# A change to a kernel

A Trainium2 kernel in raw Bass. Each change is traced through the code before it is run; then its result is given, and at the end why.

## The inputs

From the reference program:

~~~python
D_MODEL = 1024
BATCH = 1
SEQ = 1024
DEPTH = 1
SSM_WIDTH = 512
SSM_GROUP = 16
SSM_GROUPS = SSM_WIDTH // SSM_GROUP
SSM_STATE = 64
STEP_MIN = 0.001
STEP_MAX = 0.1
RET_HEADS = 4
RET_DK = 128
RET_DV = 256
RET_QK_WIDTH = RET_HEADS * RET_DK
RET_V_WIDTH = RET_HEADS * RET_DV
RET_CHUNK = 128
ROPE_BASE = 10000.0
D_FF = 4 * D_MODEL
EPS = 1e-6
IN_WIDTH = SSM_WIDTH + 2 * RET_QK_WIDTH + 2 * RET_V_WIDTH + 2 * D_MODEL
IN_SPLITS = (
    SSM_WIDTH,
    SSM_WIDTH + RET_QK_WIDTH,
    SSM_WIDTH + 2 * RET_QK_WIDTH,
    SSM_WIDTH + 2 * RET_QK_WIDTH + RET_V_WIDTH,
    SSM_WIDTH + 2 * RET_QK_WIDTH + 2 * RET_V_WIDTH,
    SSM_WIDTH + 2 * RET_QK_WIDTH + 2 * RET_V_WIDTH + D_MODEL,
)
kernel_name = "hybrid_s5_retention_gated_trunk"
_drawn_inputs = setup_inputs
def setup_inputs(seed: int = 0) -> dict:
    key = jax.random.key(seed)
    ks = jax.random.split(key, 24)
    f32 = jnp.float32
    nrm = lambda k, shape, scale: jax.random.normal(k, shape, f32) * scale
    G, P, C = SSM_GROUPS, SSM_STATE, SSM_GROUP
    x = jax.random.normal(ks[0], (BATCH, SEQ, D_MODEL), f32)
    w_in = nrm(ks[1], (DEPTH, D_MODEL, IN_WIDTH), D_MODEL ** -0.5)
    lam_re = -0.5 + nrm(ks[2], (DEPTH, G, P), 0.01)
    lam_im = math.pi * jnp.broadcast_to(jnp.arange(P, dtype=f32), (DEPTH, G, P)) + nrm(ks[3], (DEPTH, G, P), 0.01)
    b_re = nrm(ks[4], (DEPTH, G, P, C), (2.0 * C) ** -0.5)
    b_im = nrm(ks[5], (DEPTH, G, P, C), (2.0 * C) ** -0.5)
    c_re = nrm(ks[6], (DEPTH, G, C, P), (2.0 * P) ** -0.5)
    c_im = nrm(ks[7], (DEPTH, G, C, P), (2.0 * P) ** -0.5)
    d_skip = nrm(ks[8], (DEPTH, SSM_WIDTH), 1.0)
    log_step = jax.random.uniform(ks[9], (DEPTH, G), f32, math.log(STEP_MIN), math.log(STEP_MAX))
    w_glu = nrm(ks[10], (DEPTH, SSM_WIDTH, SSM_WIDTH), SSM_WIDTH ** -0.5)
    b_glu = nrm(ks[11], (DEPTH, SSM_WIDTH), 0.01)
    w_proj_ssm = nrm(ks[12], (DEPTH, SSM_WIDTH, D_MODEL), SSM_WIDTH ** -0.5)
    w_proj_ret = nrm(ks[13], (DEPTH, RET_V_WIDTH, D_MODEL), RET_V_WIDTH ** -0.5)
    w_out = nrm(ks[14], (DEPTH, D_MODEL, D_MODEL), D_MODEL ** -0.5)
    norm_mix = 1.0 + nrm(ks[15], (DEPTH, D_MODEL), 0.02)
    norm_mlp = 1.0 + nrm(ks[16], (DEPTH, D_MODEL), 0.02)
    w_up = nrm(ks[17], (DEPTH, D_MODEL, D_FF), D_MODEL ** -0.5)
    w_down = nrm(ks[18], (DEPTH, D_FF, D_MODEL), D_FF ** -0.5)
    norm_final = 1.0 + nrm(ks[19], (D_MODEL,), 0.02)
    return {"x": x, "w_in": w_in, "lam_re": lam_re, "lam_im": lam_im,
            "b_re": b_re, "b_im": b_im, "c_re": c_re, "c_im": c_im,
            "d_skip": d_skip, "log_step": log_step, "w_glu": w_glu, "b_glu": b_glu,
            "w_proj_ssm": w_proj_ssm, "w_proj_ret": w_proj_ret, "w_out": w_out,
            "norm_mix": norm_mix, "norm_mlp": norm_mlp, "w_up": w_up, "w_down": w_down,
            "norm_final": norm_final}
def setup_inputs(seed=0):
    import zlib
    import numpy as np
    out = dict(_drawn_inputs(seed))
    spreads = {}
    factors = {'lam_re': 64.0,
     'lam_im': 37.744,
     'b_re': 52.496,
     'b_im': 53.168,
     'c_re': 53.048,
     'c_im': 53.04,
     'log_step': 38.336,
     'b_glu': 45.957,
     'norm_mix': 3.938,
     'norm_mlp': 3.286,
     'norm_final': 8.182}
    for name, (base, spread) in spreads.items():
        noise = np.random.default_rng([zlib.crc32(name.encode()), seed]).standard_normal(out[name].shape)
        drawn = base * np.exp(spread * noise) if base else spread * noise
        out[name] = __import__('jax').numpy.asarray(drawn.astype(out[name].dtype))
    for name, factor in factors.items():
        out[name] = (out[name] * factor).astype(out[name].dtype)
    return out
~~~

## The kernel

This version passes the check below. Parts that the changes do not touch are left out, as marked.

~~~python
from contextlib import ExitStack
import concourse.bass as bass
from concourse import mybir
F32 = mybir.dt.float32
F32R = mybir.dt.float32r
BF16 = mybir.dt.bfloat16
I32 = mybir.dt.int32
ALU = mybir.AluOpType
ACT = mybir.ActivationFunctionType
P = 128
SEQ = 1024
D = 1024
KT = D // P
NCH = SEQ // P
HALF = 512
FF = 4096
FB = 256
N_FB = FF // FB
N_PLAIN = 2
N_WIN = N_FB - N_PLAIN
FT = FB // P
KH = KT // 2
# ... lines 23 to 25 left out
NT = SEQ // T
# ... lines 27 to 30 left out
HEADS, DK, DV = 4, 128, 256
# ... lines 32 to 38 left out
LD_U, LD_GATE, LD_GLU, LD_PA, LD_RET, LD_PB, LD_OUT, LD_MLP = 0, 4, 20, 22, 26, 50, 58, 66
GR_U, GR_GATE, GR_GLU, GR_PA, GR_RET, GR_PB, GR_OUT, GR_MLP = 0, 1, 5, 6, 8, 16, 18, 20
OUT_U, OUT_GATE, OUT_GLU, OUT_PA, OUT_RET, OUT_PB, OUT_OUT, OUT_MLP = 0, 8, 40, 48, 64, 128, 144, 160
PLAIN_OUT = 20
OUT_WIN = OUT_MLP + PLAIN_OUT * N_PLAIN
SP_Z, SP_Y, SP_YA, SP_YB, SP_M, SP_Z2, SP_HID = 0, 16, 20, 28, 36, 52, 68
# ... lines 45 to 65 left out
        self.eng, self.sem, self.n, self.off, self.mark = eng, sem, 0, 0, 0
# ... lines 67 to 76 left out
def build(nc, t):
    with ExitStack() as ctx:
        def sb(name, shape, dt=F32, where=ctx):
            return where.enter_context(nc.sbuf_tensor(name, shape, dt))
        def sem(name):
            return ctx.enter_context(nc.semaphore(name))
# ... lines 83 to 85 left out
        stage = sb("stage", [P, 2, 2 * HALF])
# ... lines 87 to 89 left out
        with ExitStack() as r:
            with ExitStack() as q:
                pw_hi = sb("pw_hi", [P, KT, FB], F32R, q)
                pw_lo = sb("pw_lo", [P, KT, FB], F32R, q)
# ... lines 94 to 99 left out
            with ExitStack() as q:
                s3_hi = sb("s3_hi", [P, KH, HALF], F32R, q)
                s3_lo = sb("s3_lo", [P, KH, HALF], F32R, q)
                s2_hi = sb("s2_hi", [P, KH, HALF], F32R, q)
                s2_lo = sb("s2_lo", [P, KH, HALF], F32R, q)
# ... lines 105 to 107 left out
            s3_sum = sb("s3_sum", [P, KH, HALF], F32, r)
# ... lines 109 to 111 left out
            s2_sum = sb("s2_sum", [P, KH, HALF], F32, r)
# ... lines 113 to 118 left out
        with ExitStack() as r:
            h_res = sb("h_res", [P, NCH, D], F32, r)
            hid_hi = sb("hid_hi", [P, FT, SEQ], F32R, r)
            dw_hi = sb("dw_hi", [P, 2, FT, HALF], F32R, r)
            dw_lo = sb("dw_lo", [P, 2, FT, HALF], F32R, r)
# ... lines 124 to 164 left out
            can = sb("can", [P, QP, T + 1, CH], F32, r)
# ... lines 166 to 202 left out
        with ExitStack() as r:
# ... lines 204 to 210 left out
            with ExitStack() as q:
                tmp = sb("tmp", [P, 3, HALF], F32, q)
                relu = tmp
# ... lines 214 to 230 left out
        raw = [sem(f"raw{i}") for i in range(2)]
        raw_qkv = [sem(f"raw_qkv{i}") for i in range(2)]
        hi_pool = sem("hi_pool")
        w_ready = sem("w_ready")
        out_ready = sem("out_ready")
# ... lines 236 to 283 left out
        merged = sem("merged")
        xr_in = [sem(f"xr_in{i}") for i in range(NCH)]
        h_ss = sem("h_ss")
        z2_scaled = sem("z2_scaled")
        z2_turned = sem("z2_turned")
        squared = sem("squared")
        s_raw = sem("s_raw")
        s_cast = sem("s_cast")
        s_done = sem("s_done")
        pool_step = sem("pool_step")
        t_ready = sem("t_ready")
        dn_ready = sem("dn_ready")
        prod = sem("prod")
# ... lines 297 to 302 stand in the diff
        f_rstd = sem("f_rstd")
        f_scaled = sem("f_scaled")
        f_done_pool = sem("f_done_pool")
        stored = sem("stored")
        nf = stage[:, 0, :]
        block = ctx.enter_context(nc.Block())
        @block.sync
        def _(sp):
            def load(n, src, k=2, waits=None):
                s = n % 2 if waits is None else waits[1]
                if waits is not None:
                    sp.wait_ge(w_ready, waits[0])
                elif n >= 2:
                    sp.wait_ge(w_ready, n - 1)
                sp.dma_start(stage[:, s, :].rearrange("p (k c) -> p k c", k=k), src).then_inc(raw[s], 16)
            w_in = t["w_in"][0].rearrange("(k p) c -> p k c", p=P)
            nmix_row = t["norm_mix"]
            sp.dma_start(x_in[:, 0, :], x_rows[:, 0, :]).then_inc(x_ready[0], 16)
            sp.dma_start(x_in[:, 1, :], x_rows[:, 1, :]).then_inc(x_ready[1], 16)
            sp.dma_start(nmix[:], bass.AP(tensor=nmix_row.tensor, offset=0, ap=[[0, P], [1, D]])).then_inc(const_in, 16)
            sp.dma_start(ident[:], t["ident"]).then_inc(ident_in, 16)
            for c in range(2, NCH):
                sp.dma_start(x_in[:, c, :], x_rows[:, c, :]).then_inc(x_ready[c], 16)
                if c in (3, 4):
                    load(c - 3, w_in[:, 2 * (c - 3):2 * (c - 3) + 2, 0:HALF])
            halves = [slice(gp * STATE, (gp + 1) * STATE) for gp in range(2)]
            ls = t["log_step"]
            for gp, rows in enumerate(halves):
                sp.dma_start(coef[rows, 2, :], bass.AP(tensor=ls.tensor, offset=gp, ap=[[0, STATE], [2, PAIRS]]),
                             allow_slow_non_contiguous=True).then_inc(lam_in, 16)
                for i, name in enumerate(("lam_re", "lam_im")):
                    sp.dma_start(coef[rows, i, :], t[name][0, gp::2, :].rearrange("g p -> p g"),
                                 allow_slow_non_contiguous=True).then_inc(lam_in, 16)
            for i in range(2, 4):
                load(i, w_in[:, 2 * i:2 * i + 2, 0:HALF])
            for gp, rows in enumerate(halves):
                for ri, name in enumerate(("b_re", "b_im")):
                    sp.dma_start(b_raw[rows, ri, :, :], t[name][0, gp::2, :, :].rearrange("g p c -> p g c"))\
                      .then_inc(par_in, 16)
                for ri, name in enumerate(("c_re", "c_im")):
                    sp.dma_start(c_raw[:, ri, :, gp * STATE:(gp + 1) * STATE],
                                 t[name][0].rearrange("(m g) c p -> (g c) m p", m=MT)).then_inc(par_in, 16)
            sp.dma_start(dskip[:], t["d_skip"].rearrange("a (m p) -> p (a m)", p=P), allow_slow_non_contiguous=True).then_inc(par_in, 16)
            sp.dma_start(bglu[:], t["b_glu"].rearrange("a (m p) -> p (a m)", p=P), allow_slow_non_contiguous=True).then_inc(par_in, 16)
            with sp.Fori(0, MT) as b:
                for i in range(4):
                    n = LD_GATE + i
                    load(n, w_in[:, 4 * (i % 2):4 * (i % 2) + 4,
# ... lines 351 to 353 left out
            for i in range(2):
                load(LD_GLU + i, w_glu[:, 2 * i:2 * i + 2, :])
            w_pa = t["w_proj_ssm"][0].rearrange("(k p) c -> p k c", p=P)
            for j in range(2):
                for i in range(2):
                    load(LD_PA + 2 * j + i, w_pa[:, 2 * i:2 * i + 2, j * HALF:(j + 1) * HALF])
            with sp.Fori(0, HEADS) as h:
                for i in range(2):
                    n = LD_RET + i
                    load(n, w_in[:, 4 * i:4 * i + 4, bass.ds(COL_G + h * DV, DV)], k=4,
                         waits=(h * 6 + (n - 1), n % 2))
                for i in range(4):
                    n = LD_RET + 2 + i
                    sp.wait_ge(w_ready, h * 6 + (n - 1))
                    dst = stage[:, n % 2, :].rearrange("p (k c) -> p k c", k=2)
                    for d0, c0, w in ((0, COL_Q, DK), (DK, COL_K, DK), (2 * DK, COL_V, DV)):
                        sp.dma_start(dst[:, :, d0:d0 + w], w_in[:, 2 * i:2 * i + 2, bass.ds(c0 + h * w, w)])\
                          .then_inc(raw_qkv[n % 2], 16)
            w_pb = t["w_proj_ret"][0].rearrange("(k p) c -> p k c", p=P)
            w_o = t["w_out"][0].rearrange("(k p) c -> p k c", p=P)
            for base, w in ((LD_PB, w_pb), (LD_OUT, w_o)):
                for j in range(2):
                    for i in range(4):
                        load(base + 4 * j + i, w[:, 2 * i:2 * i + 2, j * HALF:(j + 1) * HALF])
            w_up = t["w_up"][0].rearrange("(k p) c -> p k c", p=P)
            w_dn = t["w_down"][0].rearrange("(k p) c -> p k c", p=P)
            for f in range(N_PLAIN):
                for i in range(2):
                    load(LD_MLP + 4 * f + i, w_up[:, KH * i:KH * i + KH, f * FB:(f + 1) * FB], k=KH)
                for j in range(2):
                    load(LD_MLP + 4 * f + 2 + j, w_dn[:, FT * f:FT * f + FT, j * HALF:(j + 1) * HALF])
            def load_block(g, first):
                for i in range(2):
                    if first:
                        sp.wait_ge(w_ready, LD_MLP + 4 * N_PLAIN - 1 + i)
                    else:
                        sp.wait_ge(dn_ready, g * 2 + (i - 1))
                    sp.dma_start(stage[:, i, :].rearrange("p (k c) -> p k c", k=KH),
                                 w_up[:, KH * i:KH * i + KH, bass.ds(g * FB + N_PLAIN * FB, FB)]).then_inc(raw[i], 16)
                for j in range(2):
                    sp.wait_ge(t_ready, g * 7 + (4 if j == 0 else 7))
                    sp.dma_start(stage[:, j, :].rearrange("p (k c) -> p k c", k=FT),
                                 w_dn[:, bass.ds(g * FT + N_PLAIN * FT, FT), j * HALF:(j + 1) * HALF])\
                      .then_inc(raw[j], 16)
            load_block(0, True)
            with sp.Fori(1, N_WIN) as g:
                load_block(g, False)
            sp.wait_ge(dn_ready, 2 * N_WIN)
            nfin = t["norm_final"]
            sp.dma_start(nf, bass.AP(tensor=nfin.tensor, offset=0, ap=[[0, P], [1, D]])).then_inc(nf_in, 16)
            for p, c in enumerate(DOWN_ORDER):
                if p % 2 == 0 or p == NCH - 1:
                    sp.wait_ge(f_done, (p + 1) // 2 + 1)
                else:
                    sp.wait_ge(f_done_pool, p // 2 + 1)
                sp.dma_start(out_rows[:, c, :], h_res[:, c, :]).then_inc(stored, 16)
            sp.wait_ge(stored, 16 * NCH)
        @block.gpsimd
        def _(pool):
            def split(ready, count, s, slot, u0, n_done, freed=None, quiet=None):
                if freed is not None:
                    pool.wait_ge(out_ready, freed)
# ... lines 416 to 420 left out
                nc.gpsimd.tensor_copy(dst_hi, stage[:, s, :]).then_inc(hi_pool, 1)
# ... lines 422 to 424 left out
                nc.gpsimd.tensor_tensor(dst_lo, stage[:, s, :], dst_hi.bitcast(F32), ALU.subtract)\
                  .then_inc(w_ready, 1)
            def cast(ready, count, s, slot, u0, freed=None):
                if freed is not None:
                    pool.wait_ge(out_ready, freed)
# ... lines 430 to 432 left out
                nc.gpsimd.tensor_copy(dst_hi, stage[:, s, :]).then_inc(hi_pool, 1)
            def regular(n, gr, i, seen, freed, quiet=None):
                split(raw[n % 2], 16 * (seen + 1), n % 2, gr % 2, 2 * i, n + 1, freed=freed if i == 0 else None,
# ... lines 436 to 438 left out
            with pool.Fori(0, MT) as b:
                for i in range(4):
                    n = LD_GATE + i
                    freed = b * 8 + (OUT_GATE - 4 if i < 2 else OUT_GATE)
                    cast(raw[n % 2], b * 32 + 16 * (n // 2 + 1), n % 2, (GR_GATE + i // 2) % 2, 2 * (i % 2),
                         freed=freed if i % 2 == 0 else None)
            pool.wait_ge(w_ready, LD_GLU)
# ... lines 446 to 451 left out
            with pool.Fori(0, HEADS) as h:
                for i in range(2):
                    n = LD_RET + i
                    cast(raw[n % 2], h * 16 + 16 * (LD_RET // 2 + 1), n % 2, GR_RET % 2, 2 * i,
                         freed=h * 16 + (OUT_RET - 8) if i == 0 else None)
                for i in range(4):
                    n = LD_RET + 2 + i
                    cast(raw_qkv[n % 2], h * 96 + 48 * (i // 2 + 1), n % 2, (GR_RET + 1) % 2, 2 * i,
                         freed=h * 16 + OUT_RET if i == 0 else None)
            g_slot = LD_RET // 2 + HEADS
            for i in range(4):
                n = LD_PB + i
                cast(raw[n % 2], 16 * (g_slot + i // 2 + 1), n % 2, GR_PB % 2, 2 * i, freed=OUT_PB - 8 if i == 0 else None)
            pool.wait_ge(lo_done, SP_YB + KT)
            for base, gr in ((LD_PB, GR_PB), (LD_OUT, GR_OUT)):
                for j in range(1 if base == LD_PB else 0, 2):
                    for i in range(4):
                        n = base + 4 * j + i
                        regular(n, gr + j, i, g_slot + (n - LD_PB) // 2, OUT_PB + 8 * (gr + j - GR_PB) - 8)
            def plain_split(n, dst_hi, dst_lo, done):
                s = n % 2
                pool.wait_ge(raw[s], 16 * (g_slot + (n - LD_PB) // 2 + 1))
                nc.gpsimd.tensor_copy(dst_hi, stage[:, s, :]).then_inc(hi_pool, 1)
                pool.wait_ge(hi_pool, done)
                nc.gpsimd.tensor_tensor(dst_lo, stage[:, s, :], dst_hi.bitcast(F32), ALU.subtract)\
# ... lines 477 to 492 stand in the diff
                b11, b12 = up[0][:, :, 0:P], up[0][:, :, P:2 * P]
                b21, b22 = up[1][:, :, 0:P], up[1][:, :, P:2 * P]
                seen = g_slot + (LD_MLP - LD_PB) // 2 + 2 * N_PLAIN
                def piece(i, src):
                    slot = i % 3
                    pool.sem_inc(tick_pool, 1)
                    pc.link(nc.gpsimd.tensor_copy(t_hi[:, slot, :, :], src))
                    nc.gpsimd.tensor_tensor(t_lo[:, slot, :, :], src, t_hi[:, slot, :, :].bitcast(F32), ALU.subtract)\
                      .then_inc(t_ready, 1)
                pool.wait_ge(raw[0], g * 32 + 16 * (seen + 1))
                pool.wait_ge(raw[1], g * 32 + 16 * (seen + 1))
                pc.link(nc.gpsimd.tensor_tensor(b12, b12, b11, ALU.subtract))
                if first:
                    pool.wait_ge(out_ready, OUT_MLP + PLAIN_OUT * (N_PLAIN - 1) + 4)
                pc.link(nc.gpsimd.tensor_tensor(t_sum[:], b22, b12, ALU.subtract))
# ... lines 508 to 512 left out
                pc.link(nc.gpsimd.tensor_tensor(b11, t_sum[:], b11, ALU.subtract))
                piece(2, b11)
                pool.wait_ge(t_ready, g * 7 + 2)
                pc.link(nc.gpsimd.tensor_tensor(t_sum[:], b21, t_sum[:], ALU.subtract))
# ... lines 517 to 535 left out
        def _(pe):
            def three(out, s_hi, s_lo, m_hi_, m_lo_, first, last):
                nc.tensor.matmul(out, s_hi, m_hi_, start=first, stop=False)
                nc.tensor.matmul(out, s_hi, m_lo_, start=False, stop=False)
# ... lines 540 to 542 left out
            def features(n, slot, units, col, a_hi, a_lo, half, w_wait=None):
                if n >= 4:
                    wait_bank(n)
                for k in range(units):
                    if w_wait is not None and k % 2 == 0:
                        pe.wait_ge(w_ready, w_wait + k // 2)
# ... lines 549 to 551 left out
                mm.then_inc(out_ready, 1)
                return mm
            def quad(n0, slot, units, a_hi, a_lo, half, w_wait, a_wait=None, hooks={}):
                for k in range(units):
                    if k % 2 == 0:
                        pe.wait_ge(w_ready, w_wait + k // 2)
                    if a_wait is not None:
                        pe.wait_ge(lo_done, a_wait + k)
                    for m in range(4):
                        if k == 0 and n0 >= 4:
                            wait_bank(n0 + m)
                        mm = three(acc[:, (n0 + m) % 4, :], w_hi[:, slot, k, m * P:(m + 1) * P],
                                   w_lo[:, slot, k, m * P:(m + 1) * P], a_hi[:, k, half * HALF:(half + 1) * HALF],
                                   a_lo[:, k, half * HALF:(half + 1) * HALF], k == 0, k == units - 1)
                        if k == units - 1:
                            mm.then_inc(out_ready, 1)
# ... lines 568 to 595 left out
            def batch(b, steps):
                def gate(o):
# ... lines 598 to 603 left out
                    for k in range(KT):
                        if o % 4 == 0 and k % 4 == 0:
                            pe.wait_ge(w_ready, b * 4 + (LD_GATE + o // 4 * 2 + k // 4 + 1))
# ... lines 607 to 609 left out
                    mm.then_inc(out_ready, 1)
# ... lines 611 to 683 left out
            def g_part(h, c, k):
# ... lines 685 to 687 left out
                if c == 0 and k % 4 == 0:
                    pe.wait_ge(w_ready, h * 6 + (LD_RET + k // 4 + 1))
                mm = three(acc[:, n % 4, 0:DV], z_hi[:, k, c * P:(c + 1) * P], z_lo[:, k, c * P:(c + 1) * P],
                           wg_hi[:, k, :], wg_lo[:, k, :], k == 0, k == KT - 1)
                if k == KT - 1:
                    mm.then_inc(out_ready, 1)
            def qkv_part(h, c, k):
# ... lines 695 to 697 left out
                if c == 0 and k % 2 == 0:
                    pe.wait_ge(w_ready, h * 6 + (LD_RET + 2 + k // 2 + 1))
                mm = three(acc[:, n % 4, :], z_hi[:, k, c * P:(c + 1) * P], z_lo[:, k, c * P:(c + 1) * P],
                           w_hi[:, sq, k, :], w_lo[:, sq, k, :], k == 0, k == KT - 1)
                if k == KT - 1:
                    mm.then_inc(out_ready, 1)
            def pb_quad(k):
                slot = GR_PB % 2
                pe.wait_ge(lo_done, SP_YB + k + 1)
                if k % 2 == 0:
                    pe.wait_ge(w_ready, LD_PB + k // 2 + 1)
                for o in range(4):
# ... lines 710 to 715 left out
                    if k == KT - 1:
                        mm.then_inc(out_ready, 1)
# ... lines 718 to 778 left out
            with pe.Fori(0, HEADS - 1) as h:
                head(h, True)
            head(HEADS - 1, False)
            for j in range(2):
                for d in range(4):
                    for half in range(2):
# ... lines 785 to 789 left out
                        for k in range(KT):
                            if d == 0 and half == 0 and k % 2 == 0:
                                pe.wait_ge(w_ready, LD_PB + 4 * j + k // 2 + 1)
# ... lines 793 to 795 left out
                        mm.then_inc(out_ready, 1)
# ... lines 797 to 807 left out
            for j in range(2):
                for c in range(NCH):
# ... lines 810 to 812 left out
                    for k in range(KT):
                        if n == OUT_OUT:
                            pe.wait_ge(lo_done, SP_M + 2 * k + 2)
                        if c == 0 and k % 2 == 0:
                            pe.wait_ge(w_ready, LD_OUT + 4 * j + k // 2 + 1)
                        mm = three(acc[:, n % 4, :], m_hi[:, k, c * P:(c + 1) * P], m_lo[:, k, c * P:(c + 1) * P],
                                   w_hi[:, slot, k, :], w_lo[:, slot, k, :], k == 0, k == KT - 1)
                    mm.then_inc(out_ready, 1)
                    if j == 1 and c >= 2:
                        turn_z2(c - 2)
            def down(n0, h0, waits, order):
                for j in range(2):
                    for p, c in enumerate(order):
                        n = n0 + 8 * j + p
                        pe.wait_ge(out_free, n - 3)
                        if j == 0 and p % 4 == 0:
                            pe.wait_ge(lo_done, h0 + 2 + p // 2)
                        if p == 0:
                            pe.wait_ge(*waits[j])
                        for q in range(FT):
                            mm = three(acc[:, p % 4, :], hid_hi[:, q, c * P:(c + 1) * P],
                                       hid_lo[:, q, c * P:(c + 1) * P], dw_hi[:, j, q, :], dw_lo[:, j, q, :],
                                       q == 0, q == FT - 1)
                        mm.then_inc(out_ready, 1)
            def plain_block(f):
                n0 = OUT_MLP + PLAIN_OUT * f
                if f == 0:
                    pe.wait_ge(lo_done, SP_Z2 + 8)
                for half in range(2):
                    for q in range(FT):
                        n = n0 + FT * half + q
                        if f == 0 and n in (OUT_MLP + 1, OUT_MLP + 2):
                            turn_z2(NCH - 3 + n - OUT_MLP)
                        if f == 0 and half == 1 and q == 0:
                            pe.wait_ge(lo_done, SP_Z2 + 16)
                        pe.wait_ge(out_free, n - 3)
                        for k in range(KT):
                            if half == 0 and q == 0 and k % KH == 0:
                                pe.wait_ge(w_ready, LD_MLP + 4 * f + k // KH + 1)
                            mm = three(acc[:, n % 4, :], pw_hi[:, k, q * P:(q + 1) * P],
                                       pw_lo[:, k, q * P:(q + 1) * P], m_hi[:, k, half * HALF:(half + 1) * HALF],
                                       m_lo[:, k, half * HALF:(half + 1) * HALF], k == 0, k == KT - 1)
                        mm.then_inc(out_ready, 1)
                down(n0 + 4, SP_HID + 4 * f, [(w_ready, LD_MLP + 4 * f + 3 + j) for j in range(2)], range(NCH))
            def win_block(g, first):
                a = {"A11": (m_hi[:, 0:KH, 0:HALF], m_lo[:, 0:KH, 0:HALF]),
                     "A12": (m_hi[:, KH:KT, 0:HALF], m_lo[:, KH:KT, 0:HALF]),
                     "A22": (m_hi[:, KH:KT, HALF:SEQ], m_lo[:, KH:KT, HALF:SEQ]),
                     "S1": (m_hi[:, 0:KH, HALF:SEQ], m_lo[:, 0:KH, HALF:SEQ]),
                     "S2": (s2_hi, s2_lo), "S3": (s3_hi, s3_lo), "S4": (s4_hi, s4_lo)}
                if first:
                    pe.wait_ge(s_done, 8)
                else:
                    pe.wait_ge(taken, g * 7)
                for i, name in enumerate(("A11", "S2", "S3", "S1", "A22", "S4", "A12")):
                    pe.wait_ge(t_ready, g * 7 + (i + 1))
                    if i == 4:
                        pe.wait_ge(p1_in, g + 1)
                    if i > 4:
                        pe.wait_ge(taken, g * 7 + (i - 4))
                    for k in range(KH):
                        mm = three(aux[:, i % 4, :], t_hi[:, i % 3, k, :], t_lo[:, i % 3, k, :],
                                   a[name][0][:, k, :], a[name][1][:, k, :], k == 0, k == KH - 1)
                    mm.then_inc(prod, 1)
                down(g * 16 + OUT_WIN, g * 4 + (SP_HID + 4 * N_PLAIN), [(dn_ready, g * 2 + (1 + j)) for j in range(2)],
                     DOWN_ORDER)
            for f in range(N_PLAIN):
                plain_block(f)
# ... lines 881 to 884 left out
        def _(act):
            def hi_split(dst, src):
                nc.scalar.activation(dst, src, ACT.Copy).then_inc(hi_done, 1)
# ... lines 888 to 910 left out
            for n in range(8):
                half, m = n // MT, n % MT
                act.wait_ge(out_ready, OUT_U + n + 1)
                w = NT // 2
                ch_ins = nc.scalar.activation(u_all[:, m, :, half * w:(half + 1) * w],
                                              acc[:, n % 4, :].rearrange("p (c j) -> p j c", j=T), ACT.Copy)
# ... lines 917 to 921 left out
            for ri, dst in enumerate((ctr, cti)):
                for gp in range(2):
                    rows = slice(gp * STATE, (gp + 1) * STATE)
                    src = aux[rows, ri, :].rearrange("p (m q e c) -> p m q e c", q=QP, e=2, c=CH)[:, :, :, gp, :]
                    ins = nc.scalar.activation(dst[rows, :, :].rearrange("p (m q) c -> p m q c", m=MT), src, ACT.Copy)
# ... lines 927 to 933 left out
            def batch(b, steps):
                def gate(o):
                    d, half = o // 2, o % 2
                    act.wait_ge(out_ready, b * 8 + (OUT_GATE + o + 1))
# ... lines 938 to 943 left out
                def store_y():
                    act.wait_ge(y_prod, b + 1)
                    nc.scalar.activation(y_blk[:].rearrange("p (q e) s -> p e q s", e=2),
                                         aux[:, 2:4, :].rearrange("p e (q s) -> p e q s", q=QP), ACT.Copy)\
# ... lines 948 to 952 left out
                for o in range(8):
                    gate(o)
                    if o == steps[0]:
# ... lines 956 to 959 left out
                        nc.scalar.activation(toep[0:CH, :, :].rearrange("p (b g) s -> p b (g s)", b=2),
                                             aux[0:CH, 2:4, :], ACT.Copy).then_inc(kern_ready, 1)
# ... lines 962 to 991 left out
            for half in range(2):
                for m in range(MT):
                    n = half * MT + m
                    act.wait_ge(out_ready, OUT_GLU + n + 1)
# ... lines 996 to 999 left out
                act.wait_ge(out_ready, OUT_GLU + MT * (half + 1))
# ... lines 1001 to 1028 left out
            def g_sigmoid(h, c):
                n = OUT_RET + c
                act.wait_ge(out_ready, h * 16 + (n + 1))
                act.wait_ge(out_free, h * 16 + (n - 1))
                nc.scalar.activation(sig_t[:, c % 2, :], acc[:, n % 4, 0:DV], ACT.Sigmoid).then_inc(sig_g, 1)
            def head(h, more):
                def cnt(c):
                    return h * 8 + (c + 1)
                def take_qkv(c):
                    n = OUT_RET + NCH + c
                    act.wait_ge(out_ready, h * 16 + (n + 1))
# ... lines 1040 to 1044 left out
                    nc.scalar.activation(vv[:, c % 2, :], acc[:, n % 4, 2 * DK:], ACT.Copy).then_inc(out_free, 1)
# ... lines 1046 to 1059 left out
                def hi_yb(k, cols=slice(0, SEQ)):
                    dst, src = z_hi[:, k, cols], yb_raw[:, k, cols]
                    if cols.stop < SEQ:
                        nc.scalar.activation(dst, src, ACT.Copy).then_inc(hi_part, 1)
# ... lines 1064 to 1066 left out
                for s in range(1, NCH + 4):
                    if s <= NCH:
                        take_qkv(s - 1)
                    if s == NCH and not more:
                        act.wait_ge(out_ready, OUT_PB)
# ... lines 1072 to 1082 left out
                    if s >= NCH and not more:
# ... lines 1084 to 1086 left out
                        elif s == NCH + 1:
                            act.wait_ge(yb_stored, NCH * HEADS - 1)
                            for k in (KT - 2, KT - 1):
                                hi_yb(k, slice(0, SEQ - P))
                        elif s == NCH + 2:
                            act.wait_ge(yb_stored, NCH * HEADS)
                            for k in (KT - 2, KT - 1):
                                hi_yb(k, slice(SEQ - P, SEQ))
# ... lines 1095 to 1113 left out
            with act.Fori(0, HEADS - 1) as h:
                head(h, True)
            head(HEADS - 1, False)
# ... lines 1117 to 1125 left out
            act.wait_ge(out_ready, OUT_OUT)
# ... lines 1127 to 1130 left out
            act.wait_ge(out_ready, OUT_OUT + 8)
# ... lines 1132 to 1144 left out
                    hi_z2(c - 2)
            hi_z2(NCH - 2)
            hi_z2(NCH - 1)
            def hidden_hi(n, src, q, half):
                act.wait_ge(squared, n + 1)
                hi_split(hid_hi[:, q, half * HALF:(half + 1) * HALF], src)
            def s_hi(n, dst, src):
                act.wait_ge(s_raw, n)
                nc.scalar.activation(dst, src, ACT.Copy).then_inc(s_cast, 1)
            def plain_block(f):
                n0 = OUT_MLP + PLAIN_OUT * f
                act.wait_ge(out_free, n0)
                for n in range(4):
# ... lines 1158 to 1172 stand in the diff
                  .then_inc(s_cast, 1)
            for u in range(2):
                act.wait_ge(s_done, 5 + u)
                nc.scalar.activation(s4_hi[:, 2 * u:2 * u + 2, :], s4_sum[:, 2 * u:2 * u + 2, :], ACT.Copy)\
                  .then_inc(s_cast, 1)
            def win_block(g, first):
                h0 = g * 4 + 4 * N_PLAIN
                act.wait_ge(prod, g * 7 + 1)
                act.wait_ge(lo_done, h0 + SP_HID)
                nc.scalar.activation(tmp[:, 0, :], aux[:, 0, :], ACT.Copy).then_inc(p1_in, 1)
                act.wait_ge(out_ready, g * 16 + OUT_WIN)
                dw_hi_part(g, 0)
                for i, (src, q, half) in enumerate(((c_tmp[:], 1, 1), (tmp[:, 2, :], 0, 1), (tmp[:, 1, :], 1, 0),
                                                    (tmp[:, 0, :], 0, 0))):
                    hidden_hi(h0 + i, src, q, half)
                dw_hi_part(g, 1)
            def dw_hi_part(g, j):
                act.wait_ge(raw[j], g * 32 + 16 * (LD_RET // 2 + HEADS + (LD_MLP - LD_PB) // 2 + 2 * N_PLAIN + 2))
                nc.scalar.activation(dw_hi[:, j, :, :].rearrange("p k c -> p (k c)"), stage[:, j, :], ACT.Copy)\
# ... lines 1192 to 1195 left out
            for p, c in enumerate(DOWN_ORDER):
# ... lines 1197 to 1201 left out
                for s, after in ((1, 4), (3, 5), (5, 7)):
                    if p == after:
                        r = DOWN_ORDER[s]
                        act.wait_ge(f_rstd, 1 if s < 4 else 2)
                        nc.scalar.activation(h_res[:, r, :], h_res[:, r, :], ACT.Copy, scale=rs2[:, s:s + 1])\
                          .then_inc(f_scaled, 1)
        @block.vector
        def _(dve):
# ... lines 1210 to 1212 left out
            def lo_split(dst, src, hi):
                V.tensor_tensor(dst, src, hi.bitcast(F32), ALU.subtract).then_inc(lo_done, 1)
            def weight_lo(n, slot, u0, done):
                dve.wait_ge(hi_pool, done)
                V.tensor_tensor(w_lo[:, slot, u0:u0 + 2, :].rearrange("p k c -> p (k c)"), stage[:, n % 2, :],
                                w_hi[:, slot, u0:u0 + 2, :].rearrange("p k c -> p (k c)").bitcast(F32), ALU.subtract)\
                 .then_inc(w_ready, 1)
            def rstd(dst, a, width, done=None):
                w = dst.shape[-1]
# ... lines 1222 to 1226 left out
                for step in range(3):
                    to = dst if step == 2 else y
# ... lines 1229 to 1405 left out
            def powers(pr, pi, i0, count):
                n = 1
                while n < count:
                    src, dst, top = slice(i0, i0 + n), slice(i0 + n, i0 + 2 * n), slice(i0 + n - 1, i0 + n)
# ... lines 1410 to 1439 left out
            def prepare(b):
# ... lines 1441 to 1452 left out
                flat = can[:].rearrange("p q t c -> p (q t c)")
# ... lines 1454 to 1464 left out
            def scan(b):
# ... lines 1466 to 1485 left out
                hr, hi = [hst[:, ri, :, 1:NT + 1] for ri in range(2)]
                t1r, t1i, t2r, t2i = [a[:, ri].rearrange("p (q n) -> p q n", q=QP) for a in (t1, x) for ri in range(2)]
                V.tensor_tensor(hr, t1r, t2i, ALU.subtract)
                V.tensor_tensor(hi, t1i, t2r, ALU.add).then_inc(scanned, 1)
# ... lines 1490 to 1567 left out
            for n in range(16):
                i = (n + MT) % GA
                dve.wait_ge(out_ready, OUT_PA + n + 1)
# ... lines 1571 to 1668 left out
            for n in range(16):
                d, half = n // 2, n % 2
                hs = slice(half * HALF, (half + 1) * HALF)
                dve.wait_ge(out_ready, OUT_PB + n + 1)
# ... lines 1673 to 1679 left out
            def add_h(n, c, j):
                dve.wait_ge(out_ready, n + 1)
                hs = slice(j * HALF, (j + 1) * HALF)
# ... lines 1683 to 1710 left out
            def z_pair(w, kh, half, u):
                return w[:, KH * kh + 2 * u:KH * kh + 2 * u + 2, half * HALF:(half + 1) * HALF].bitcast(F32)
# ... lines 1713 to 1716 left out
            def form_s2(u):
                dve.wait_ge(s_raw, 1 + u)
                link(V.tensor_tensor(raw_pair(s2_sum, u), raw_pair(s1_sum, u), z_pair(m_hi, 0, 0, u), ALU.subtract))
                V.tensor_tensor(raw_pair(s2_sum, u), raw_pair(s2_sum, u), z_pair(m_lo, 0, 0, u), ALU.subtract)\
                 .then_inc(s_raw, 1)
            def form_s3(u):
                link(V.tensor_tensor(raw_pair(s3_sum, u), z_pair(m_hi, 0, 0, u), z_pair(m_hi, 0, 1, u), ALU.subtract))
                link(V.tensor_tensor(raw_pair(s_part, u), z_pair(m_lo, 0, 0, u), z_pair(m_lo, 0, 1, u), ALU.subtract))
                V.tensor_tensor(raw_pair(s3_sum, u), raw_pair(s3_sum, u), raw_pair(s_part, u), ALU.add).then_inc(s_raw, 1)
            def form_s4(u):
                dve.wait_ge(s_raw, 3 + u)
                link(V.tensor_tensor(raw_pair(s4_sum, u), z_pair(m_hi, 1, 0, u), z_pair(m_lo, 1, 0, u), ALU.add))
                V.tensor_tensor(raw_pair(s4_sum, u), raw_pair(s4_sum, u), raw_pair(s2_sum, u), ALU.subtract)\
                 .then_inc(s_raw, 1)
            def s_lo(n, dst, src, hi):
                dve.wait_ge(s_cast, n)
                V.tensor_tensor(dst, src, hi.bitcast(F32), ALU.subtract).then_inc(s_done, 1)
            def lo_s1(u):
                s_lo(5 + u, m_lo[:, 2 * u:2 * u + 2, HALF:SEQ], raw_pair(s1_sum, u), m_hi[:, 2 * u:2 * u + 2, HALF:SEQ])
            def lo_s(n, hi, lo, src, u):
                s_lo(n, lo[:, 2 * u:2 * u + 2, :], raw_pair(src, u), hi[:, 2 * u:2 * u + 2, :])
            def down(n0, order):
                for j in range(2):
                    for p, c in enumerate(order):
                        n = n0 + 8 * j + p
                        dve.wait_ge(out_ready, n + 1)
                        hs = slice(j * HALF, (j + 1) * HALF)
                        V.tensor_tensor(h_res[:, c, hs], h_res[:, c, hs], acc[:, p % 4, :], ALU.add)\
                         .then_inc(out_free, 1)
                        yield j, p
            def plain_block(f):
                n0 = OUT_MLP + PLAIN_OUT * f
                dve.wait_ge(out_free, n0)
                for n in range(4):
                    q, half = n % FT, n // FT
                    hs = slice(half * HALF, (half + 1) * HALF)
                    dve.wait_ge(out_free, n0 + n + 1)
                    V.tensor_tensor(relu[:, n % 2, :], relu[:, n % 2, :], relu[:, n % 2, :], ALU.mult)\
                     .then_inc(squared, 1)
                    dve.wait_ge(hi_done, SP_HID + 4 * f + n + 1)
                    lo_split(hid_lo[:, q, hs], relu[:, n % 2, :], hid_hi[:, q, hs])
                    if f == 0 and n in (1, 2):
# ... lines 1759 to 1779 stand in the diff
                                dw_hi[:, j, :, :].rearrange("p k c -> p (k c)").bitcast(F32), ALU.subtract)\
                 .then_inc(dn_ready, 1)
            def win_block(g, last):
                h0, n0 = g * 4 + 4 * N_PLAIN, g * 7
                x, u, w, v = [tmp[:, i, :] for i in range(3)] + [c_tmp[:]]
                def add(dst, src, bank):
                    V.tensor_tensor(dst, src, aux[:, bank, :], ALU.add).then_inc(taken, 1)
                def square(c, n):
                    dve.wait_ge(taken, n0 + n)
                    V.scalar_tensor_tensor(out=c, in0=c, scalar=0.0, in1=c, op0=ALU.max, op1=ALU.mult)\
                     .then_inc(squared, 1)
                def lo(i, src, q, half):
                    hs = slice(half * HALF, (half + 1) * HALF)
                    dve.wait_ge(hi_done, h0 + (SP_HID + i + 1))
                    lo_split(hid_lo[:, q, hs], src, hid_hi[:, q, hs])
                dve.wait_ge(p1_in, g + 1)
                dve.wait_ge(prod, n0 + 2)
                add(u, x, 1)
                dve.wait_ge(prod, n0 + 3)
                dve.wait_ge(taken, n0 + 1)
                add(w, u, 2)
                dve.wait_ge(prod, n0 + 4)
                dve.wait_ge(taken, n0 + 2)
# ... lines 1803 to 1806 left out
                dve.wait_ge(prod, n0 + 5)
# ... lines 1808 to 1810 left out
                dve.wait_ge(prod, n0 + 6)
# ... lines 1812 to 1814 left out
                dve.wait_ge(prod, n0 + 7)
# ... lines 1816 to 1820 left out
                for j, p in down(g * 16 + OUT_WIN, DOWN_ORDER):
# ... lines 1822 to 1837 left out
            for f in range(N_PLAIN):
                plain_block(f)
# ... lines 1840 to 1849 left out
def tables():
# ... lines 1851 to 1854 left out
    lg = np.log(1.0 - 2.0 ** (-5.0 - np.arange(HEADS, dtype=np.float64)))
# ... lines 1856 to 1873 left out
~~~

## The check

Each version is built for the chip and then run in the instruction-level simulator with its race detector on. The run must end, and the outputs must be finite and agree with the reference within bounds. A version can fail by a data race, a semaphore race, a deadlock, NaN or inf, wrong values, a read of memory that it has not written, or a refusal by the build. The simulator fills memory that was never written with NaN and refuses most reads of bytes that still belong to an earlier tile. The race detector takes semaphore waits and drains, with what follows from them, as order. Queue order serves between TensorE's matmuls and transposes, except in the row-tile case below; on another engine it does not order a compute instruction's write after an earlier compute instruction's read, whatever the distance. It also counts as data races, when nothing orders them, two engines on one PSUM bank and 32-partition quadrant, reads included; two matmuls from different row tiles of one tiling mode into one bank and quadrant; and two Pool instructions in which different Q7 cores both read or both write the same 16 partitions, the cores being counted from each operand's start partition. A wait on an engine's compute instruction covers its earlier compute instructions. Most reads of SBUF or PSUM bytes last written under another tensor's name are refused, padding included.

## Change 1, to the kernel above

~~~diff
--- before.py
+++ after.py
@@ -297,6 +297,7 @@
         taken = sem("taken")
         p1_in = sem("p1_in")
         dw_cast = sem("dw_cast")
+        second_cast = sem("second_cast")
         nf_in = sem("nf_in")
         f_ss = sem("f_ss")
         f_done = sem("f_done")
@@ -477,16 +478,13 @@
                   .then_inc(w_ready, 1)
             def flat(w):
                 return w.rearrange("p k c -> p (k c)")
-            for f in range(N_PLAIN):
-                pool.wait_ge(out_ready, OUT_MLP - 8 if f == 0 else OUT_MLP + 4)
-                for i in range(2):
-                    n = LD_MLP + 4 * f + i
-                    plain_split(n, flat(pw_hi[:, KH * i:KH * i + KH, :]), flat(pw_lo[:, KH * i:KH * i + KH, :]), n + 1)
-                for j in range(2):
-                    n = LD_MLP + 4 * f + 2 + j
-                    if f > 0:
-                        pool.wait_ge(out_ready, OUT_MLP + PLAIN_OUT * (f - 1) + 4 + 8 * (j + 1))
-                    plain_split(n, flat(dw_hi[:, j, :, :]), flat(dw_lo[:, j, :, :]), n + 1)
+            pool.wait_ge(out_ready, OUT_MLP - 8)
+            for i in range(2):
+                n = LD_MLP + i
+                plain_split(n, flat(pw_hi[:, KH * i:KH * i + KH, :]), flat(pw_lo[:, KH * i:KH * i + KH, :]), n + 1)
+            for j in range(2):
+                n = LD_MLP + 2 + j
+                plain_split(n, flat(dw_hi[:, j, :, :]), flat(dw_lo[:, j, :, :]), n + 1)
             pc = Chain(pool, pool_step)
             def win_block(g, first):
                 up = [stage[:, i, :].rearrange("p (k c) -> p k c", k=KH) for i in range(2)]
@@ -1158,15 +1156,21 @@
                     act.wait_ge(out_ready, n0 + n + 1)
                     act.wait_ge(lo_done, SP_HID + 4 * f + n - 1)
                     nc.scalar.activation(relu[:, n % 2, :], acc[:, n % 4, :], ACT.Relu).then_inc(out_free, 1)
-                    if n >= 1:
-                        hidden_hi(4 * f + n - 1, relu[:, (n - 1) % 2, :], (n - 1) % FT, (n - 1) // FT)
-                hidden_hi(4 * f + 3, relu[:, 1, :], 1, 1)
+                    hidden_hi(4 * f + n, relu[:, n % 2, :], n % FT, n // FT)
+            def second_hi(i, dst):
+                act.wait_ge(raw[i % 2], 16 * (LD_RET // 2 + HEADS + (LD_MLP - LD_PB) // 2 + 2 + i // 2 + 1))
+                nc.scalar.activation(dst, stage[:, i % 2, :], ACT.Copy).then_inc(second_cast, 1)
             plain_block(0)
+            for i in range(2):
+                second_hi(i, pw_hi[:, KH * i:KH * i + KH, :].rearrange("p k c -> p (k c)"))
             for u in range(2):
                 s_hi(3 + u, s2_hi[:, 2 * u:2 * u + 2, :], s2_sum[:, 2 * u:2 * u + 2, :])
+            for j in range(2):
+                act.wait_ge(out_ready, OUT_MLP + 4 + 8 * (j + 1))
+                second_hi(2 + j, dw_hi[:, j, :, :].rearrange("p k c -> p (k c)"))
+            plain_block(1)
             for u in range(2):
-                s_hi(5 + u, s3_hi[:, 2 * u:2 * u + 2, :], s3_sum[:, 2 * u:2 * u + 2, :])
-            plain_block(1)
+                s_hi(5 + 2 * u, s3_hi[:, 2 * u:2 * u + 2, :], s3_sum[:, 2 * u:2 * u + 2, :])
             act.wait_ge(s_raw, 8)
             for u in range(2):
                 nc.scalar.activation(m_hi[:, 2 * u:2 * u + 2, HALF:SEQ], s1_sum[:, 2 * u:2 * u + 2, :], ACT.Copy)\
@@ -1759,21 +1763,36 @@
                         form_s1(n - 1)
                     if f == 0 and n == 3:
                         form_s2(0)
-                    if f == 1 and n < 2:
-                        form_s4(n)
-                    if f == 1 and n >= 2:
+                    if f == 1 and n == 0:
+                        second_lo(3, dw_lo[:, 1, :, :], dw_hi[:, 1, :, :])
+                        form_s4(0)
+                    if f == 1 and n == 1:
+                        form_s3(1)
+                    if f == 1 and n == 2:
+                        form_s4(1)
+                    if f == 1 and n == 3:
                         for u in range(2):
-                            lo_s(2 * n + u - 3, (s2_hi, s3_hi)[n - 2], (s2_lo, s3_lo)[n - 2],
-                                 (s2_sum, s3_sum)[n - 2], u)
+                            lo_s(1 + u, s2_hi, s2_lo, s2_sum, u)
                 for j, p in down(n0 + 4, range(NCH)):
-                    if f == 0 and j == 0 and p == 3:
+                    if f == 0 and j == 0 and p in (1, 3):
+                        ks = slice(KH * (p // 2), KH * (p // 2) + KH)
+                        second_lo(p // 2, pw_lo[:, ks, :], pw_hi[:, ks, :])
+                    if f == 0 and (j, p) == (0, 7):
                         form_s2(1)
-                    if f == 0 and (j, p) in ((0, 7), (1, 3)):
-                        form_s3(j)
-                    if f == 1 and j == 0 and p in (2, 5):
-                        lo_s1(p // 4)
+                    if f == 0 and (j, p) == (1, 3):
+                        form_s3(0)
+                    if f == 0 and (j, p) == (1, 6):
+                        second_lo(2, dw_lo[:, 0, :, :], dw_hi[:, 0, :, :])
+                    if f == 1 and j == 0 and p in (1, 3):
+                        lo_s(3 + p // 2, s3_hi, s3_lo, s3_sum, p // 2)
+                    if f == 1 and j == 0 and p in (5, 7):
+                        lo_s1(p // 2 - 2)
                     if f == 1 and j == 1 and p in (2, 5):
                         lo_s(7 + p // 4, s4_hi, s4_lo, s4_sum, p // 4)
+            def second_lo(i, dst, hi):
+                dve.wait_ge(second_cast, i + 1)
+                V.tensor_tensor(dst.rearrange("p k c -> p (k c)"), stage[:, i % 2, :],
+                                hi.rearrange("p k c -> p (k c)").bitcast(F32), ALU.subtract).then_inc(w_ready, 1)
             def dw_lo_part(g, j):
                 dve.wait_ge(dw_cast, g * 2 + (1 + j))
                 V.tensor_tensor(dw_lo[:, j, :, :].rearrange("p k c -> p (k c)"), stage[:, j, :],
~~~

### Trace

1. Hunks in order.
   - New semaphore `second_cast`.
   - Pool: the `f` loop shrinks to block 0 (`pw_hi/lo`, `dw_hi/lo`, loads LD_MLP..LD_MLP+3 = 66..69). Pool's waits for block 1 go.
   - Scalar: `hidden_hi` follows each relu at once. `second_hi(0..3)` copies `stage` into `pw_hi` and `dw_hi` for loads 70..73. The s3 casts move behind `plain_block(1)`.
   - Vector: `second_lo(0..3)` writes `pw_lo` and `dw_lo` and increments `w_ready`. The `form_s*` and `lo_s*` calls are spread differently.

2. Names and operands. `second_hi` is an SBUF-to-SBUF ScalarE copy of 1024 elements. `second_lo` is a VectorE subtract with all operands in SBUF from partition 0. In/out shapes agree: `KH*FB` = 4*256 = 1024 and `FT*HALF` = 2*512 = 1024. `second_lo` is defined after `plain_block` but before its call, so the closure resolves. All legal.

3. Raw counts in `second_hi`. Load 70 waits for 16*(13+4+8+2+0+1) = 448. The old `plain_split` had `g_slot + (n - LD_PB)//2 + 1` = 17+10+1 = 28, times 16 = 448. Loads 72 and 73 give 29 against 17+11+1 = 29. They agree.

4. Is `pw_hi` overwritten while TensorE still reads it? TensorE reads it for outputs 160..163. ScalarE passed `act.wait_ge(out_ready, n0 + n + 1)` with n=3, that is 164, before `second_hi(0)`. `second_lo(0)` follows `second_cast` 1 and inherits that. For `dw_hi`, `out_ready` 172 and 180 are waited for before indexes 2 and 3, which matches the eight outputs of each j. Those WAR hazards are covered.

5. Can the new ScalarE order hang?
   - Block 0, n=0: relu, then `squared` 1, which VectorE gives after `out_free` n0+1. VectorE then waits for `hi_done`, which `hidden_hi` gives. Later n repeat this.
   - `s_hi(3)` and `s_hi(4)` need `s_raw` 3 and 4, from `form_s2(0)` at n=3 and `form_s2(1)` at (0,7).
   - `second_lo(1)` at (0,3) needs cast 2, hence load 71, hence `w_ready` 70.
   - `second_lo(2)` at (1,6) needs cast 3, hence load 72 (`w_ready` 71, from `second_lo(0)`) and `out_ready` 172; all are earlier.
   - `second_lo(3)` at block 1, n=0 needs cast 4, which precedes ScalarE's first relu of that block.
   No cycle.

6. The s chain. `s_raw`: s1 gives 1 and 2, s2 gives 3 and 4, `form_s3(0)` 5, `form_s4(0)` 6, `form_s3(1)` 7, `form_s4(1)` 8. The casts wait for 5 and 7 for s3, then 8 for s1. `s_cast` is 1,2 (s2), 3,4 (s3), 5,6 (s1), 7,8 (s4). VectorE consumes them as `lo_s(1+u)`, `lo_s(3+p//2)` at p 1,3, `lo_s1(0)` and `lo_s1(1)` at p 5,7, and `lo_s(7..)` in j=1. `s_done` counts 1 to 8 in the same order, so `s_done` 5 and 6 still mean s1. The address overlay of s3 against `pw` depends partly on lines left out; the casts now come after `out_ready` 184, when TensorE's up matmuls of block 1 are done, so the move is only later.

7. Who now increments `w_ready`, and in what order? Value n+1 must mean that load n is split. Pool gives 67, 68, 69, 70 for loads 66..69. VectorE is meant to give 71..74. For those values to hold, VectorE's first increment must be ordered after Pool's fourth, the low part of `dw` j=1 (load 69).

8. Trace what precedes `second_lo(0)`, at block 0, (j,p) = (0,1).
   - `dve.wait_ge(out_ready, n + 1)` with n = 160+4+1, value 166. TensorE reached it through `waits[0]` = `(w_ready, LD_MLP + 3)` = 69, Pool's third. The j=1 wait for 70 comes later, after eight outputs.
   - `dve.wait_ge(second_cast, 1)`: ScalarE waited for `out_ready` 164, `squared`, and `raw[0]` for load 70.
   - Load 70 on SP waits for `w_ready` n-1 = 69 again. Load 69 was issued earlier on SP, but the Trainium skill's DMA page says completion is not FIFO per issuing engine, and Pool's processing of it is not implied anyway.
   - `hi_pool` would reveal Pool's progress, but no printed wait on this path uses it for load 69.
   So only Pool's increments up to 69 are ordered before VectorE's first.

9. Could load 69's split still be pending at that point? By dependences, yes: Pool may run it late while TensorE, ScalarE and VectorE move on through loads 66..68 and 70. `second_lo(0)` then lifts `w_ready` from 69 to 70.
   - TensorE's `(w_ready, LD_MLP + 3 + 1)` = 70 for down j=1 may be met by Pool's fourth or by VectorE's first. In the second case `dw_lo[:, 1]` is unwritten.
   - SP's wait before load 71, `w_ready` 70, has the same two candidates. In the second case load 71 overwrites `stage[:, 1, :]` under Pool's read.
   Two unordered engines incrementing one semaphore whose exact value is waited on is the semaphore race in the check's wording.

10. Did the earlier version have this? Its block 1 splits ran on Pool behind load 69's split, through `hi_pool` and its own queue, so values came from one engine. Where engines are mixed elsewhere, an explicit handover stands, such as `pool.wait_ge(w_ready, LD_GLU)` or `pool.wait_ge(lo_done, SP_YB + KT)`. The new handover from Pool to VectorE has none in the printed lines.

11. The later increments: `second_lo(1)` depends on load 71 and on `w_ready` 70, which itself is ambiguous. The window loads wait for 73 and 74, downstream of that. The opening Pool wait `out_ready` 184 in `win_block` is unchanged and sound.

12. Weighing. Counts, hazards of the casts and liveness hold. In normal timing Pool finishes load 69 long before output 165, since 96 matmuls of the up stage come between, so values would probably be right and no data would be lost. The ordering is still missing, and a detector that follows semaphore order should report that the wait for 70 can be met by different increments. The attendant data races rest on the same gap and would be reported through it. The forecast is a semaphore race on `w_ready`.

Verdict before the run: it fails with a semaphore race (chance of passing: 13 in 100).

### Result

The version failed with a semaphore race.

~~~text
SemaphoreRace: DVE (I-8575) increments semaphore 118:w_ready from 70 to 71 and is not ordered after SP (I-283)'s wait for it >= 70, which can be met by Pool (I-562) (incremented it to 70) and also by this update: on hardware the wait may pass after either.
~~~

## Trying a fix

Steps 7 to 9 found this: the 70-to-71 update is VectorE's `second_lo(0)`, SP's wait for 70 guards load 71, and Pool's 70 closes load 69. The repair here orders VectorE's first increment after Pool's fourth; a `w_ready` wait inside `second_lo` does so.

~~~diff
--- before.py
+++ after.py
@@ -1791,4 +1791,6 @@
                         lo_s(7 + p // 4, s4_hi, s4_lo, s4_sum, p // 4)
             def second_lo(i, dst, hi):
+                if i == 0:
+                    dve.wait_ge(w_ready, LD_MLP + 4)
                 dve.wait_ge(second_cast, i + 1)
                 V.tensor_tensor(dst.rearrange("p k c -> p (k c)"), stage[:, i % 2, :],
~~~

Only Pool can raise `w_ready` to 70, so VectorE's 71 now follows it, and 72 to 74 follow on one engine. That covers the waits of SP and TensorE alike. Pool's load 69 needs only `w_ready` 68 and `hi_pool`, nothing later from VectorE, so no cycle arises. No count or space changes. The remaining risk is a hidden fault in the moved s-chain, whose buffers partly rest on left-out lines. Chance of passing: 83 in 100.

The patched version passed the check.

The pass confirms that ordering VectorE's first increment behind Pool's fourth was enough, and shows no fault in the s-chain, the forecast's reservation about left-out lines. It was not run on a chip. The patch cures the fault and keeps the whole change; it gives up only VectorE passing `second_lo(0)` before load 69 is split. Against "needs only `w_ready` 68 and `hi_pool`", that split also waits for `raw[1]`, behind Pool's `out_ready` 152.

## Why change 1 failed

An increment that a wait did not count is safe when ordered after the wait, or after the increments that it counted. The message states the first half; the passing wait uses the second. Before the change both blocks' splits ran on Pool, each gated by `hi_pool`, so one engine gave the values 67 to 74. On a chip, an early 70 could let load 71 overwrite `stage[:, 1, :]` under Pool's read; that needs a very late split and was not run.

The trace in hindsight. The forecast was right, by the reported cause. Steps 8 and 9 decided it. Step 9 credits its definition of the race to "the check's wording"; the check only lists a semaphore race, and it is the message that spells out the missing order. Two unordered incrementers are not enough by themselves: the order against the wait, or against the increments that it counted, decides.

Step 11 is false in "The opening Pool wait `out_ready` 184": the value is right (160+20+4), but two `raw` waits and the `b12` subtract come first. The recounts 448, 166, 172 and 184 hold; the 96 matmuls of step 12 take `three` at its name, for its end is left out. Step 6 leaned on a left-out `form_s1`. TensorE's wait for 70 shared the gap and is covered by the same order in the patched version, which keeps the casts and their order and so supports steps 4 to 6 under the simulator.

To carry over. When part of a counted semaphore's increments moves to another engine, check that the new engine's first increment is ordered after the old engine's last one, or, against each wait that does not count it, after that wait or after the increments that the wait counted. A wait on the count before the last does not by itself order it against a wait for the last.
